# A change to a kernel

A Trainium2 kernel in Tile. Each change is traced through the code before it is run; then its result is given, and at the end why.

## The inputs

From the reference program:

~~~python
D_MODEL = 1024
BATCH = 1
SEQ = 512
DEPTH = 1
POOL_WINDOWS = (2, 4, 8, 16)
POOL_GROUPS = len(POOL_WINDOWS)
POOL_GROUP_W = 128
POOL_W = POOL_GROUPS * POOL_GROUP_W
N_HEADS = 8
HEAD_DIM = 64
N_KV_GROUPS = 2
HEADS_PER_GROUP = N_HEADS // N_KV_GROUPS
ATTN_W = N_HEADS * HEAD_DIM
KV_W = N_KV_GROUPS * HEAD_DIM
N_KV_SLOTS = 6
N_NSA_BRANCHES = 3
CMP_BLOCK = 32
CMP_STRIDE = 16
CMP_HIDDEN = 128
SEL_BLOCK = 64
N_SELECT = 16
WINDOW = 512
QUERY_CHUNK = 16
ROPE_THETA = 500000.0
ROT_DIM = HEAD_DIM // 4
N_MERGE = 2
D_FF = 2816
CONV_WIDTH = 3
IN_W = POOL_W + ATTN_W + N_KV_SLOTS * KV_W + N_HEADS * N_NSA_BRANCHES + N_MERGE * D_MODEL
RMS_EPS = 1e-6
NEG_INF = -1e30
SEL_FORCE = 1e9
kernel_name = "hybrid_pool_nsa_convffn"
_drawn_inputs = setup_inputs
def setup_inputs(seed: int = 0) -> dict:
    key = jax.random.key(seed)
    ks = jax.random.split(key, 20)
    f32 = jnp.float32
    def nrm(k, shape, s):
        return jax.random.normal(k, shape, f32) * s
    x = jax.random.normal(ks[0], (BATCH, SEQ, D_MODEL), f32)
    offsets = jax.random.randint(ks[1], (BATCH, 1), 0, 4096, dtype=jnp.int32)
    positions = (jnp.arange(SEQ, dtype=jnp.int32)[None, :] + offsets).astype(jnp.int32)
    return {
        "x": x,
        "positions": positions,
        "mix_norm_g": 1.0 + nrm(ks[2], (DEPTH, D_MODEL), 0.05),
        "w_in": nrm(ks[3], (DEPTH, D_MODEL, IN_W), D_MODEL ** -0.5),
        "q_norm_g": 1.0 + nrm(ks[4], (DEPTH, HEAD_DIM), 0.05),
        "k_norm_g": 1.0 + nrm(ks[5], (DEPTH, 3, HEAD_DIM), 0.05),
        "cmp_pe": nrm(ks[6], (DEPTH, 2, CMP_BLOCK, HEAD_DIM), 0.1),
        "cmp_w1": nrm(ks[7], (DEPTH, 2, CMP_BLOCK, HEAD_DIM, CMP_HIDDEN), (CMP_BLOCK * HEAD_DIM) ** -0.5),
        "cmp_w2": nrm(ks[8], (DEPTH, 2, CMP_HIDDEN, HEAD_DIM), CMP_HIDDEN ** -0.5),
        "pool_w": nrm(ks[9], (DEPTH, POOL_GROUPS, POOL_GROUP_W, POOL_GROUP_W), POOL_GROUP_W ** -0.5),
        "pool_scale": 1.0 + nrm(ks[10], (DEPTH, POOL_W), 0.1),
        "w_pool_out": nrm(ks[11], (DEPTH, POOL_W, D_MODEL), POOL_W ** -0.5),
        "w_nsa_out": nrm(ks[12], (DEPTH, ATTN_W, D_MODEL), ATTN_W ** -0.5),
        "w_out": nrm(ks[13], (DEPTH, D_MODEL, D_MODEL), D_MODEL ** -0.5),
        "ffn_norm_g": 1.0 + nrm(ks[14], (DEPTH, D_MODEL), 0.05),
        "w_up": nrm(ks[15], (DEPTH, D_MODEL, 2 * D_FF), D_MODEL ** -0.5),
        "conv_w": nrm(ks[16], (DEPTH, CONV_WIDTH, D_FF), CONV_WIDTH ** -0.5),
        "conv_b": nrm(ks[17], (DEPTH, D_FF), 0.01),
        "w_down": nrm(ks[18], (DEPTH, D_FF, D_MODEL), D_FF ** -0.5),
    }
def setup_inputs(seed=0):
    import zlib
    import numpy as np
    out = dict(_drawn_inputs(seed))
    spreads = {}
    factors = {'q_norm_g': 8.0, 'k_norm_g': 8.0, 'cmp_pe': 4.043, 'conv_b': 8.0}
    for name, (base, spread) in spreads.items():
        noise = np.random.default_rng([zlib.crc32(name.encode()), seed]).standard_normal(out[name].shape)
        drawn = base * np.exp(spread * noise) if base else spread * noise
        out[name] = jnp.asarray(drawn.astype(out[name].dtype))
    for name, factor in factors.items():
        out[name] = (out[name] * factor).astype(out[name].dtype)
    return out
~~~

## The kernel

This version passes the check below. Parts that the changes do not touch are left out, as marked.

~~~python
import math
from contextlib import ExitStack, contextmanager
import concourse.bass as bass
import concourse.tile as tile
from concourse import mybir
from concourse._compat import with_exitstack
F32 = mybir.dt.float32
F32R = mybir.dt.float32r
I32 = mybir.dt.int32
AF = mybir.ActivationFunctionType
ALU = mybir.AluOpType
AX = mybir.AxisListType.X
P = 128
T = 512
NT = 4
D = 1024
KD = 8
H = 8
DH = 64
NB = 31
FF = 2816
KF = 22
EPS = 1e-6
BIG = 1e30
INV = [1.0, 0.1939227432012558, 0.03760603070259094, 0.007292664609849453,
       0.0014142135623842478, 0.00027424818836152554, 5.3182957344688475e-05,
       1.0313385246263351e-05]
MAGIC = 12582912.0
# ... lines 29 to 31 left out
PAR = {}
# ... lines 33 to 37 left out
NPAR = _o
CST = {}
# ... lines 40 to 43 left out
NCST = CST["mask"][0]
PAGES = 56
RINGS = {"wraw": 3, "whi": 3, "wlo": 3}
PLAIN = 3
DIRECT = (0, 1, 3)
GROUPS = (0, 3, 7, 11, 14)
AT = (3, 8, 12, 16)
FILL = {f: (0, 0, 0, 0) for f in range(22)}
FILL.update({f: (0, 1, 0, 0) for f in range(3, 22)})
FILL[3] = (0, 4, 0, 0)
FILL.update({f: (0, 1, 1, 0) for f in range(8, 17)})
FILL.update({20: (0, 0, 0, 0), 21: (0, 0, 0, 0)})
TRIES = 12
RESERVE = 3
BASE = 5.0
LEAD = 0.1
SWITCH = 0.02
RATE = 331000.0
LANDS = (1.0, 1.0, 1.5, 1.5, 2.0, 2.0)
EXTRA = 0.7
TRIALS = ((0.6, RATE, 0.0), (1.0, RATE, 1.5), (1.6, RATE, 0.5), (1.0, 0.9 * RATE, 1.0))
AHEAD = 2
def _span(x):
    ap = [list(v) for v in x.ap]
    row = ap[0][0] or 1
    p0, f0 = divmod(x.offset, row) if ap[0][1] > 1 else (0, x.offset)
    lo = hi = f0
    for st, n in ap[1:]:
        if st < 0:
            lo += st * (n - 1)
        else:
            hi += st * (n - 1)
    return p0, p0 + ap[0][1], lo, hi + 1
def _cols(x):
    n = 1
    for _, c in list(x.ap)[1:]:
        n *= c
    return n
class Op:
    __slots__ = ("i", "eng", "calls", "cost", "tail", "land", "deps", "succ", "allocs", "tiles", "stream", "left",
                 "ready", "start", "fin", "due", "hand", "port")
    def __init__(self, i, eng, stream):
        self.i, self.eng, self.stream = i, eng, stream
        self.calls, self.cost, self.tail, self.land = [], 0.0, 0.0, 0
        self.deps, self.succ, self.allocs, self.tiles = set(), [], [], set()
        self.due, self.port = 0.0, False
class Engine:
    def __init__(self, plan, name):
        self.plan, self.name = plan, name
    def __getattr__(self, method):
        def call(*a, **kw):
            self.plan.note(self.name, method, a, kw)
        return call
class Plan:
    OUT = ("out", "accum_out", "ap")
    FIFO = ("wraw", "whi", "wlo")
    def __init__(self, nc, found):
        self.found, self.made, self.slot = found, [], {}
        self.real = {"PE": nc.tensor, "ACT": nc.scalar, "DVE": nc.vector, "POOL": nc.gpsimd, "SP": nc.sync}
        self.engines = [Engine(self, n) for n in ("PE", "ACT", "DVE", "POOL", "SP")]
        self.ops, self.tag, self.writes, self.reads, self.users = [], {}, {}, {}, {}
        self.caps, self.rank, self.count, self.psum, self.early = {}, {}, {}, set(), {}
        self.fine = set()
        self.stream, self.open, self.after = "m", None, []
        self.span, self.lead, self.base = [0, 0], LEAD, BASE
    def tile(self, pool, shape, dt, name, tag, bufs, psum=False):
        if self.found:
            if tag not in self.caps:
                for i in range(bufs):
                    pool.tile(self.found[2][tag, i], dt, name=tag, tag="%s.%d" % (tag, i), bufs=1)
            at = self.found[1][len(self.made)]
            t = pool.tile(list(shape), dt, name=name, tag="%s.%d" % (tag, at), bufs=1)
        else:
            t = pool.tile(list(shape), dt, name=name, tag=tag, bufs=bufs)
        n = t.tensor.name
        self.made.append((n, list(shape)))
        self.tag[n] = tag
        self.caps[tag] = bufs
        self.users[n] = []
        self.rank[n] = self.count.get(tag, 0)
        self.count[tag] = self.rank[n] + 1
        if psum:
            self.psum.add(n)
        return t
    @contextmanager
    def on(self, stream):
        old, self.stream = self.stream, stream
        yield
        self.stream = old
    @contextmanager
    def unit(self):
        self.open = "new"
        yield
        self.open = None
    @contextmanager
    def behind(self, *ops):
        old, self.after = self.after, list(ops)
        yield
        self.after = old
    def last(self):
        return self.ops[-1]
    def note(self, eng, method, a, kw):
        if self.open is None or self.open == "new":
            op = Op(len(self.ops), eng, self.stream)
            op.deps.update(o.i for o in self.after)
            self.ops.append(op)
            if self.open == "new":
                self.open = op
            if method == "transpose":
                op.cost += SWITCH
        else:
            op = self.open
            assert op.eng == eng
        outs = [a[0]] if a else []
        outs += [v for k, v in kw.items() if k in self.OUT and v is not None]
        ins = [v for v in a[1:] if hasattr(v, "tensor")]
        ins += [v for k, v in kw.items() if k not in self.OUT and hasattr(v, "tensor")]
        op.calls.append((method, a, kw))
        cost, tail, land = self.price(eng, method, outs, ins, a, kw)
        op.cost += cost
        op.port |= eng == "POOL" and method[:6] == "tensor" or eng == "DVE" and not any(
            x.tensor.name in self.psum for x in ins)
        op.tail = tail
        op.land = max(op.land, land)
        if kw.get("accum_op") is not None:
            ins.append(outs[0])
        for x, w in [(x, False) for x in ins] + [(x, True) for x in outs]:
            n = x.tensor.name
            if n not in self.tag:
                continue
            r = (0, 999, 0, 1 << 30) if n in self.psum and n not in self.fine else _span(x)
            past = list(self.writes.get(n, ()))
            if w:
                past += self.reads.get(n, ())
            for o, q in past:
                if o is not op and r[0] < q[1] and q[0] < r[1] and r[2] < q[3] and q[2] < r[3]:
                    op.deps.add(o.i)
            (self.writes if w else self.reads).setdefault(n, []).append((op, r))
            if not self.users[n]:
                op.allocs.append(n)
            if op not in self.users[n][-1:]:
                self.users[n].append(op)
    def price(self, eng, method, outs, ins, a, kw):
        n = max(_cols(x) for x in outs + ins)
        if method == "dma_start":
            x = outs[0]
            size = x.ap[0][1] * _cols(x) * 4 if hasattr(x, "ap") else 0
            return (0.87 if eng == "POOL" else 0.45), 0.0, size * (1.75 if kw.get("accum_op") is not None else 1.0)
        if eng == "PE":
            n = _cols(a[2])
            c = max(n / 2250.0 + (0.005 if n < 300 else 0.0), 0.109)
            return c * (2 if method == "matmul" and a[1].dtype == F32 else 1), 0.17, 0
        if eng == "ACT":
            c = 0.19 + n * 0.000835
            if any(_cols(x) == 1 for x in ins):
                c += 0.09
            if kw.get("accum_out") is not None:
                c += 0.19
            if a[2] in (AF.Sin,):
                c += 1.28
            return c, 0.0, 0
        if eng == "DVE":
            wide = [x for x in ins if _cols(x) > 1]
            if method == "tensor_tensor_reduce":
                return 0.24 + n * 0.00105, 0.0, 0
            if len(wide) > 1 or method == "tensor_reduce" or any(x.tensor.name in self.psum for x in wide):
                return 0.15 + n * (0.00105 if method != "scalar_tensor_tensor" else 0.00114), 0.0, 0
            return 0.2 + n * 0.00054, 0.0, 0
        if method == "memset":
            return 0.1 + n * 0.0008, 0.0, 0
        return 0.12 + n * 0.0023, 0.0, 0
    def run(self, key, reserve, land, rate=RATE, extra=EXTRA, fixed=None):
        ops = self.ops
        ahead = 0 if fixed else AHEAD
        engs = ("PE", "ACT", "DVE", "POOL", "SP")
        free = {t: [(0.0, "", i) for i in range(c)] for t, c in self.caps.items()}
        slot = self.slot if fixed else {}
        nxt = {t: 0 for t in self.FIFO}
        left = {n: len(u) for n, u in self.users.items()}
        clock = dict.fromkeys(engs, 0.0)
        port, now, line = [0.0, ""], [0.0], [0]
        queue = {e: [] for e in engs}
        count = dict.fromkeys(engs, 0)
        pool = {e: [] for e in engs}
        heads = {}
        for o in ops:
            o.left, o.ready, o.start, o.hand = len(o.deps), 0.0, None, []
            if o.eng == "PE":
                heads.setdefault(o.stream, []).append(o)
            elif not o.left:
                pool[o.eng].append(o)
        at = dict.fromkeys(heads, 0)
        done = {"m": 0.0, "f": 0.0}
        total = {s: sum(o.cost for o in l if s == "f" or self.span[0] <= o.i <= self.span[1]) for s, l in heads.items()}
        order = []
        def finish(o):
            for n in o.tiles:
                left[n] -= 1
                if not left[n]:
                    free[self.tag[n]].append((max(u.fin for u in self.users[n]) + 0.06, n, slot[n][1]))
            for s in o.succ:
                s.left -= 1
                s.ready = max(s.ready, o.start + o.cost if s.eng == o.eng and not o.land else o.fin + 0.06)
                if not s.left and s.eng != "PE":
                    pool[s.eng].append(s)
        def settle(limit):
            while True:
                act = [l for l in queue.values() if l and l[0][0] <= now[0]]
                t = min((l[0][0] for l in queue.values() if l and l[0][0] > now[0]), default=1e18)
                head = None
                if act:
                    l = min(act, key=lambda l: l[0][1])
                    if now[0] + l[0][1] * len(act) <= t:
                        t, head = now[0] + l[0][1] * len(act), l
                if t > limit:
                    return False
                for l in act:
                    l[0][1] -= (t - now[0]) / len(act)
                now[0] = t
                if head:
                    o = head.pop(0)[2]
                    o.fin = t + land + (extra if o.eng == "POOL" else 0.0)
                    finish(o)
                    return True
        def when(o):
            t, seen = o.ready, {}
            for n in o.allocs:
                g = self.tag[n]
                seen[g] = k = seen.get(g, 0) + 1
                f = free[g]
                if fixed:
                    past = [x[0] for x in f if x[1:] == slot[n]]
                    if not past:
                        return None
                    t = max(t, past[0])
                    continue
                if g in nxt and self.rank[n] != nxt[g] or n in self.early and self.early[n] != line[0]:
                    return None
                if len(f) < k + (0 if g != "pg" else ahead if n in self.early else reserve if o.stream == "f" else 0):
                    return None
                t = max(t, min(f)[0] if k == 1 else sorted(f)[k - 1][0])
            return max(t, clock[o.eng], port[0] if o.port and o.eng != port[1] else 0.0)
        def pick(e):
            if fixed:
                o = fixed[e][count[e]] if count[e] < len(fixed[e]) else None
                w = None if o is None or o.left else when(o)
                return None if w is None else (w, o)
            if e == "PE":
                best = None
                for s, l in heads.items():
                    if at[s] < len(l) and not l[at[s]].left:
                        w = when(l[at[s]])
                        if w is not None:
                            first = (done["m"] <= min(done["f"] + self.lead, 0.999)) == (s == "m")
                            w2 = max(w - 0.1, clock[e]) if first else w + 1e-6
                            if best is None or w2 < best[0]:
                                best = (w2, w, l[at[s]])
                return best and (best[1], best[2])
            c = [(when(o), o) for o in pool[e]]
            c = [x for x in c if x[0] is not None]
            if not c:
                return None
            m = min(x[0] for x in c)
            return min(((key[o.i], w, o.i, o) for w, o in c if w <= m + 0.12))[1::2]
        dirty = dict.fromkeys(engs, True)
        while len(order) < len(ops):
            best = None
            for e in engs:
                p = pick(e)
                if p and (best is None or p[0] < best[0]):
                    best = p
            if settle(best[0] if best else 1e17):
                continue
            if best is None:
                raise RuntimeError("no order found: %d of %d" % (len(order), len(ops)))
            w, o = best
            o.start = w
            clock[o.eng] = w + o.cost
            if o.port:
                port[:] = [w + o.cost, o.eng]
            o.fin = w + o.cost + o.tail
            if o.land:
                queue[o.eng].append([w + o.cost + 0.7, o.land / rate, o])
            count[o.eng] += 1
            if o.eng == "PE":
                at[o.stream] += 1
                if o.stream == "f" or self.span[0] <= o.i <= self.span[1]:
                    done[o.stream] += o.cost / total[o.stream]
            else:
                pool[o.eng].remove(o)
            for n in o.allocs:
                g = self.tag[n]
                f = free[g]
                past = [x for x in f if x[1:] == slot[n]][0] if fixed else min(f)
                slot[n] = past[1:]
                f.remove(past)
                for u in self.users.get(past[1], ()):
                    u.hand.append(o)
                if g in nxt:
                    nxt[g] += 1
                if n in self.early:
                    line[0] += 1
            order.append(o)
            if not o.land:
                finish(o)
        settle(1e17)
        while settle(1e17):
            pass
        self.slot = slot
        return order, max(clock.values())
    def dues(self, order):
        lost, end, due = 0.0, 0.0, {}
        for o in order:
            if o.eng == "PE":
                lost += max(0.0, o.start - end)
                end = o.start + o.cost
                due[o.i] = o.start - lost + self.base
        for o in reversed(order):
            d = due.get(o.i, 1e9)
            for s in o.succ + o.hand:
                d = min(d, s.due - 0.06 - (o.fin - o.start))
            o.due = d
    def search(self, tries, reserve):
        for n, u in self.users.items():
            for o in u:
                o.tiles.add(n)
        for o in self.ops:
            for d in o.deps:
                self.ops[d].succ.append(o)
        key = [float(o.i) for o in self.ops]
        best = None
        for i in range(tries):
            order, _ = self.run(key, reserve, LANDS[i % len(LANDS)])
            self.dues(order)
            key = [o.due for o in self.ops]
            fixed = {e: [o for o in order if o.eng == e] for e in ("PE", "ACT", "DVE", "POOL", "SP")}
            spans = sum(self.run(key, 0, *trial, fixed)[1] for trial in TRIALS)
            if best is None or spans < best[0]:
                best = (spans, [o.i for o in order], self.slot)
        size, at = {}, {n: x[1] for n, x in best[2].items()}
        for n, shape in self.made:
            home = self.tag[n], at.get(n, 0)
            if math.prod(shape) > math.prod(size.get(home, [0])):
                size[home] = shape
        for g, c in self.caps.items():
            for i in range(c):
                size.setdefault((g, i), size[g, 0])
        return best[1], [at.get(n, 0) for n, _ in self.made], size
    def emit(self):
        for i in self.found[0]:
            o = self.ops[i]
            for method, a, kw in o.calls:
                getattr(self.real[o.eng], method)(*a, **kw)
@with_exitstack
def hybrid_layer(ctx: ExitStack, tc: tile.TileContext, found, first, xT, pos, par, cst, poolw, w1, wa, wb, wf,
# ... lines 399 to 401 left out
    PE, ACT, DVE, POOL, SP = pl.engines
    sb = ctx.enter_context(tc.tile_pool(name="sb", bufs=1))
    ps = ctx.enter_context(tc.tile_pool(name="ps", bufs=1, space=bass.MemoryType.PSUM, reuse_waits="tile"))
    dr = ctx.enter_context(tc.tile_pool(name="dr", bufs=1, space=bass.MemoryType.DRAM))
    ctx.enter_context(tc.manual_schedule())
    def f32(ap):
        return ap.bitcast(F32)
    def page(name, shape=(P, T), dt=F32):
        return pl.tile(sb, shape, dt, name, "pg", PAGES)
    def soon(name, dt=F32):
        t = page(name, dt=dt)
        pl.early[t.tensor.name] = len(pl.early)
        return t
    def keep(name, shape, dt=F32, bufs=1):
        return pl.tile(sb, shape, dt, name, "t_" + name, bufs)
    def bank(tag, shape=(P, T)):
        return pl.tile(ps, shape, F32, tag, tag, {"mm": 2, "tr": 3, "av": 1, "sc": 1}[tag], psum=True)
    def split(dst_hi, dst_lo, src, scale=None):
        if scale is None:
            ACT.activation(dst_hi, src, AF.Copy)
            DVE.tensor_sub(dst_lo, src, f32(dst_hi))
        else:
            ACT.activation(dst_hi, src, AF.Copy, scale=scale)
            DVE.scalar_tensor_tensor(dst_lo, src, scale, f32(dst_hi), op0=ALU.mult, op1=ALU.subtract)
    def split_by_dma(hi, lo, x):
        ACT.activation(lo, x, AF.Copy, scale=-1.0)
        POOL.dma_start(lo, x, accum_op=ALU.add)
        ACT.activation(hi, x, AF.Copy)
    def ring(name, dt=F32):
        return pl.tile(sb, (P, 1024), dt, name, name, RINGS[name])
# ... lines 432 to 445 left out
    def flat(ap):
        return ap.rearrange("p k n -> p (k n)")
    def mm3(pt, wh, wl, xh, xl, k0, k1, koff=0, nk=None, first=0):
        nk = k1 if nk is None else nk
        for k in range(k0, k1):
            c = slice((k - koff) * P, (k - koff + 1) * P)
            with pl.unit():
                PE.matmul(pt, wh[:, c], xh[k], start=(k == first), stop=False)
                PE.matmul(pt, wh[:, c], xl[k], start=False, stop=False)
                PE.matmul(pt, wl[:, c], xh[k], start=False, stop=(k == nk - 1))
    def rsqrt(dst, v, tmp):
        y, a = dst, tmp
        DVE.tensor_copy(a, v.bitcast(I32))
        DVE.tensor_scalar(y.bitcast(I32), a, -0.5, 1597463007.0, op0=ALU.mult, op1=ALU.add)
        for _ in range(3):
            DVE.scalar_tensor_tensor(a, y, -0.5, y, op0=ALU.mult, op1=ALU.mult)
            DVE.tensor_mul(a, a, v)
            DVE.scalar_tensor_tensor(y, a, 1.5, y, op0=ALU.add, op1=ALU.mult)
# ... lines 464 to 469 left out
    def C(n):
        return cs[:, CST[n][0]:CST[n][1]]
    def R(n):
        return pr[:, PAR[n][0]:PAR[n][1]]
# ... lines 474 to 481 left out
    x0 = pl.tile(sb, (P, 8 + T), F32, "x0", "ptc", 1)
    mixg = x0[:, 0:8]
    POOL.memset(ones, 1.0)
    HALF = T // 2
# ... lines 486 to 496 left out
    def load_x(k):
        xr[k] = page("xr") if k else x0[:, 8:]
        if k:
            SP.dma_start(xr[k], xT[k])
    def round_a(k):
        wh, wl = wak[k]
        for a, b, s, e in ((xh, wh, k == 0, False), (xl, wh, False, False), (xh, wl, False, k == KD - 1)):
            for t in range(NT):
                st = a[k][:, t * P:(t + 1) * P]
                with pl.unit():
                    PE.matmul(psq[t], st, b[:, 0:512], start=s, stop=e)
                    PE.matmul(pskt[:, t // 2, t % 2], st, b[:, 512:768], start=s and t % 2 == 0, stop=e,
                              skip_group_check=True)
    def square_x(k):
        if k == 0:
            ACT.activation(acc, xr[k], AF.Square)
        else:
            sq = page("sq")
            ACT.activation(sq, xr[k], AF.Square)
            DVE.tensor_add(acc, acc, sq)
    rb = keep("rb", (P, T))
    def norm_rstd(acc_tile, dst, tag):
        pt = bank(tag)
        with pl.unit():
            for t in range(NT):
                PE.matmul(pt[:, t:t + 1], acc_tile[:, t * P:(t + 1) * P], ones[:, 0:1], start=True, stop=True)
        v = page("nrv", (P, 2, NT))
        DVE.tensor_scalar(v[:, 0], pt[:, 0:NT], 1.0 / D, EPS, op0=ALU.mult, op1=ALU.add)
        rsqrt(dst, v[:, 0], v[:, 1])
    def bcast_rstd(col, dst, tag):
        dg = page("diag", (P, NT, P))
        for t in range(NT):
            DVE.tensor_scalar_mul(dg[:, t], ident, col[:, t:t + 1])
        pt = bank(tag)
        with pl.unit():
            for t in range(NT):
                PE.matmul(pt[:, t * P:(t + 1) * P], ones, dg[:, t], start=True, stop=True)
        ACT.activation(dst, pt, AF.Copy)
    small = page("small", (P, 6, 48))
    load_x(0)
    for k in range(KD):
# ... lines 538 to 543 left out
        else:
            raw, wak[0] = ring("wraw"), (ring("whi", F32R), ring("wlo", F32R))
            for c in (slice(0, 512), slice(512, 768)):
                SP.dma_start(raw[:, c], wa[0][:, c])
                DVE.tensor_copy(wak[0][0][:, c], raw[:, c])
            cast = pl.last()
            for c in (slice(0, HALF), slice(HALF, T)):
                ACT.activation(xh[0][:, c], xr[0][:, c], AF.Copy, scale=mixg[:, 0:1])
# ... lines 552 to 569 left out
    A, KQ, KH, KL = (ang[:, i] for i in range(4))
# ... lines 571 to 609 left out
    for c, (k0, k1) in enumerate(((0, 3), (3, 6), (6, 8))):
        raw = ring("wraw")
        SP.dma_start(raw[:, :(k1 - k0) * 280], flat(wb[:, k0:k1]))
        for j in range(k1 - k0):
            home = ("pp", 10) if len(bw) < 5 else ("pt", 6)
            hi, lo = (pl.tile(sb, (P, 280), F32R, n, home[0], home[1]) for n in ("bh", "bl"))
# ... lines 616 to 640 left out
    def rope_on(x, tmp, idx, n):
        np_ = x.shape[0]
        ct = rope[:np_, 0, idx].rearrange("p a b -> p (a b)")
        for o, i in ((0, 1), (1, 0)):
            DVE.tensor_mul(tmp[:, :, o * 8:(o + 1) * 8], x[:, :, i * 8:(i + 1) * 8],
                           rope[:np_, 1, idx, o][:, None, :].to_broadcast([np_, n, 8]))
        DVE.tensor_mul(x[:, :, 0:16], x[:, :, 0:16], ct[:, None, :].to_broadcast([np_, n, 16]))
        DVE.tensor_add(x[:, :, 0:16], x[:, :, 0:16], tmp)
    def rope_qk(t):
        x, y = qp[t], kp[t]
        DVE.tensor_mul(x[:, :, 0:16], x[:, :, 0:16], gq[:, None, :].to_broadcast([P, 8, 16]))
        y4 = y.rearrange("p (b g) d -> p b g d", b=2)
        DVE.tensor_mul(y4, y4, gkv[:, 1:3][:, :, None, :].to_broadcast([P, 2, 2, DH]))
        tmp = page("rt", (P, 12, 16))
        rope_on(x, tmp[:, 0:8], t, 8)
        rope_on(y, tmp[:, 8:12], t, 4)
# ... lines 657 to 662 left out
    QT, KT = {}, {}
    def halves_of(dst, c, src):
        o = 64 - c
        ACT.activation(dst[c:c + 64], src, AF.Copy)
        DVE.tensor_sub(dst[o:o + 64], src, f32(dst[c:c + 64]))
# ... lines 668 to 695 left out
    def feature(i, hi, lo):
        wh, wl = weights(flat(wf[i]), 1024)
        pt = bank("mm")
        mm3(pt, wh, wl, hi, lo, 0, KD)
        return pt
    KC = {}
    gpy, thn = [None] * 8, [None] * 8
    tdr = [pl.tile(dr, (P, T), F32, "tdr", "tdr", 8) for _ in range(8)]
    gdr = [pl.tile(dr, (P, T), F32, "gdr", "gdr", 8) for _ in range(8)]
# ... lines 705 to 707 left out
    with pl.on("f"):
        for i in range(2):
# ... lines 710 to 715 left out
            for a in range(2):
# ... lines 717 to 719 left out
                KC[i, a] = pl.tile(sb, (P, 8, 2, 64), F32R, "kcs", ("ptc", "t_cst")[a], 1)
# ... lines 721 to 738 left out
        def gate(lst, f, base):
            pt = feature(base + f, xh, xl)
            lst[f] = page("th")
            DVE.tensor_mul(lst[f], pt, rb)
            ACT.activation(lst[f], lst[f], AF.Tanh, scale=0.5)
            if lst is thn:
                SP.dma_start(tdr[f], thn[f])
        def mix(gi):
            hi, lo = pooled[gi]
            pt = bank("mm")
            with pl.unit():
                PE.matmul(pt, pwh[:, gi], hi, start=True, stop=False)
                PE.matmul(pt, pwh[:, gi], lo, start=False, stop=False)
                PE.matmul(pt, pwl[:, gi], hi, start=False, stop=True)
            yh_, yl_ = page("yph", dt=F32R), page("ypl", dt=F32R)
            split(yh_, yl_, pt, pscale[:, gi:gi + 1])
            yph.append(yh_)
            ypl.append(yl_)
        def pool_out(c):
            wh, wl = weights(wpo[c].rearrange("p a k n -> p (a k n)"), 1024)
            for f in (2 * c, 2 * c + 1):
                o = (f % 2) * 512
                pt = bank("mm")
                mm3(pt, wh[:, o:o + 512], wl[:, o:o + 512], yph, ypl, 0, 4)
                DVE.scalar_tensor_tensor(gpy[f], gpy[f], 1.0, pt, op0=ALU.add, op1=ALU.mult)
                SP.dma_start(gdr[f], gpy[f])
# ... lines 765 to 799 left out
    for i in range(2):
        w1s = []
        for j in range(4):
            w1t = pl.tile(sb, (P, T), F32, "w1", "pp", 10)
# ... lines 804 to 830 left out
    def compress_out(i):
        pk = bank("tr")
        PE.matmul(pk[0:64, 0:64], chid[i].rearrange("p g n -> p (g n)"), w2[:, i], start=True, stop=True)
        return pk
    pk = compress_out(0)
# ... lines 836 to 844 left out
    rope_on(x, keep("kct", (64, 1, 24))[:, :, :16], 4, 1)
    ks = keep("kcsp", (64, 2, 2, DH), F32R)
    kx = x.to_broadcast([64, 2, DH])
    split(ks[:, 0], ks[:, 1], kx)
    pk = compress_out(1)
    vst = keep("vst", (P, 2, 2, P), F32R)
# ... lines 851 to 861 left out
    def compress_kt():
        pt = bank("tr")
        with pl.unit():
            for s in range(2):
                PE.transpose(pt[:, s * 64:(s + 1) * 64], f32(ks[:, s].rearrange("p a d -> p (a d)")),
                             ident[0:64, 0:64])
        ACT.activation(kcm_.rearrange("p g s n -> p s g n"), pt[:, 0:128].rearrange("p (s g n) -> p s g n", s=2, g=2), AF.Copy)
    cps, cst_ = {}, {}
    PTc = {g: pl.tile(sb, (P, 2, T), F32R, "ptc", "ptc", 1) for g in range(2)}
    def cmp_scores(g, r):
# ... lines 872 to 875 left out
        with pl.unit():
            for t in range(NT):
                for k in range(2):
                    PE.matmul(pt[:, t, k].rearrange("p s n -> p (s n)"), QT[r, t][:, 2 * g + k],
                              kcm_[:, g].rearrange("p s n -> p (s n)"), start=(t == 0 and k == 0),
                              stop=(t == NT - 1 and k == 1), skip_group_check=True)
        er = e[:, 8 * r:8 * r + 8].rearrange("p (t k) n -> p t k n", k=2)
        DVE.tensor_add(er, pt[:, :, :, 0], C("cmask").rearrange("p (t n) -> p t n", t=NT)[:, :, None]
# ... lines 884 to 898 left out
    def cmp_transpose(g):
        pts = [bank("tr", (P, NT, P)) for _ in range(2)]
        st = cst_[g].rearrange("p (r t k) a n -> p r t (k a n)", r=2, t=NT)
        with pl.unit():
            for r in range(2):
                for i in range(NT):
                    PE.transpose(pts[r][:, i], f32(st[:, r, i]), ident)
        for r in range(2):
            ACT.activation(PTc[g][:, r], pts[r].rearrange("p a b -> p (a b)"), AF.Copy)
# ... lines 908 to 910 left out
    def scores(h, i):
# ... lines 912 to 921 left out
        if n > 2:
            pp = [pl.tile(sb, (P, T), F32, "pp", "pp", 10)[:, :n * P].rearrange("p (j k) -> p j k", k=P) for _ in range(2)]
        else:
            x = pl.tile(sb, (P, T), F32, "pp", "pp", 10).rearrange("p (b j k) -> p b j k", b=2, k=P)
            pp = [x[:, b, :n] for b in range(2)]
        for b in range(2):
            DVE.tensor_tensor_reduce(out=pp[b], in0=pt[:, 0:n, b], in1=mask[:, NT - n:NT], scale=1.0,
                                     scalar=3.0e38, op0=ALU.add, op1=ALU.min, accum_out=sm[:, 0, b:b + 1])
        for b in range(2):
            ACT.activation(pp[b], pp[b], AF.Exp, bias=sm[:, 0, b:b + 1], scale=-1.0,
                           accum_out=sm[:, 1, b:b + 1])
        DVE.reciprocal(sm[:, 2], sm[:, 1])
        for b in range(2):
# ... lines 935 to 937 left out
    BLOCKS = (((0, 0), (0, 1), (0, 2), (0, 3)), ((1, 1), (1, 2), (1, 3)),
              (None, (3, 3), (2, 2), (2, 3)))
    PZ = [[page("pz", dt=F32R) for _ in range(2)] for _ in range(2)]
# ... lines 941 to 944 left out
    def transposes(h, *parts):
# ... lines 946 to 952 left out
        for (b, r), pt in zip(parts, pts):
            hi, lo = PZ[b] if r == 2 else (pl.tile(sb, (P, T), F32R, "pt", "pt", 6) for _ in range(2))
# ... lines 955 to 958 left out
    def av(h, b):
# ... lines 960 to 965 left out
        if b == 1:
            PE.matmul(o, vst[:, g, h // 2 % 2], PTc[g][:, h % 2], start=False, stop=False)
            parts = parts[::-1]
        for r, s, j, t0 in parts:
            n = 512 - t0
            v = vv[j][:, 2 * b + g]
            def low():
                PE.matmul(o[:, t0:], v.rearrange("p a d -> p (a d)"), lo[r][:, s:s + n], start=False, stop=False)
            if b == 1:
                low()
            PE.matmul(o[:, t0:], v.rearrange("p a d -> p (a d)"), hi[r][:, s:s + n],
                      start=(b == 0 and j == 0), stop=(b == 1 and j == 0))
            if b == 0:
                low()
    def av_out(h):
        o = po[h]
        c = h % 2
        tmp = keep("ot", (64, T))
        if c == 0:
            Oraw[h // 2] = keep("oraw", (P, T))
        x = Oraw[h // 2]
        ACT.activation(tmp[0:64], o[64:128], AF.Copy)
        DVE.tensor_add(x[c * 64:(c + 1) * 64], o[0:64], tmp[0:64])
        if c == 1:
            split(Oh[h // 2], Ol[h // 2], x)
# ... lines 991 to 999 left out
    extra[4, 0] = lambda: cmp_transpose(1)
    extra.update({(1, 2 + 4 * r): (lambda r=r: cmp_scores(1, r)) for r in range(2)})
    extra[2, 4] = lambda: cmp_softmax(1)
    for h in range(H):
        def nxt(i):
            if h + 1 < H:
                scores(h + 1, i)
        steps = (lambda: nxt(3), lambda: transposes(h, (0, 0), (0, 1), (0, 2)), lambda: nxt(2), lambda: None,
                 lambda: nxt(1), lambda: transposes(h, (1, 0), (1, 1), (1, 2)),
                 lambda: av(h, 0), lambda: nxt(0), lambda: av(h, 1), lambda: av_out(h))
        for si, step in enumerate(steps):
            step()
            if (h, si) in extra:
                extra[h, si]()
    tail = pl.last()
    pl.span[1] = tail.i
    turn = [0]
    def any_bank():
        turn[0] += 1
        return bank(("mm", "tr", "tr", "mm", "tr", "av")[turn[0] % 6])
    H2 = T // 2
    LO, HI = slice(0, H2), slice(H2, T)
    def sums_of(b1, b2):
        ta, tb = page("ta"), page("tb")
        DVE.tensor_sub(ta[:, :H2], b1[:, :H2], b1[:, H2:])
        DVE.scalar_tensor_tensor(ta[:, H2:], ta[:, :H2], -1.0, b2[:, H2:], op0=ALU.mult, op1=ALU.subtract)
        DVE.tensor_sub(tb[:, :H2], b2[:, H2:], b1[:, H2:])
        DVE.scalar_tensor_tensor(tb[:, H2:], ta[:, H2:], -1.0, b2[:, :H2], op0=ALU.mult, op1=ALU.subtract)
        return ta, tb
    def back(x):
        n = x.ap[1][1]
        return bass.AP(tensor=x.tensor, offset=x.offset + n - 1, ap=[list(x.ap[0]), [-1, n]])
    def product(bank_, a, b, k0, nk=4):
        ah, al = a
        bh, bl = b
        for k in range(nk):
            c = slice(k * P, (k + 1) * P)
            with pl.unit():
                for j, (w, x) in enumerate(((ah, bh), (ah, bl), (al, bh))):
                    PE.matmul(back(bank_[:, :H2]), w[:, c], back(x(k)), start=k0 and k == 0 and j == 0,
                              stop=k == nk - 1 and j == 2, skip_group_check=True)
    def raws(w, row, first, second, when):
        r1, r2 = soon("r1")[:, :w], soon("r2")[:, :w]
        with pl.behind(*when):
            SP.dma_start(r1, first)
            SP.dma_start(r2, second)
        return w, row, r1, r2
    def raws_of(i):
        if i < KF:
            return raws(512, flat(wup[i, 0]), flat(wup[i, 1, :, 0:4]), flat(wup[i, 1, :, 4:8]), begun[-1:])
        i -= KF
        if i < 4:
            return raws(512, flat(wdz[2 * i]), flat(wdz[2 * i + 1, :, 0:4]), flat(wdz[2 * i + 1, :, 4:8]), begun[-1:])
    ahead = []
    def seven(i, pre=False):
        if not ahead:
            ahead.append(raws_of(i))
        w, row, r1, r2 = ahead.pop()
        if pre:
            rl, rh = soon("ra"), soon("rb")
# ... lines 1060 to 1067 left out
        def pair():
            return soon("sh", F32R)[:, :w], soon("sl", F32R)[:, :w]
        def summed(x):
            lo, hi = soon("sl", F32R)[:, :w], soon("sh", F32R)[:, :w]
            split_by_dma(hi, lo, x)
            return hi, lo
# ... lines 1074 to 1080 left out
            a11, a12 = (tuple(q[:, i * w:(i + 1) * w] for q in a1) for i in range(2))
        s3 = soon("s3")[:, :w]
        DVE.tensor_add(s3, rl, r1)
        h5 = summed(r2)
        DVE.tensor_add(r1, r1, r2)
        h3 = summed(s3)
        DVE.tensor_add(rl, rl, r1)
        h1 = summed(r1)
        h2 = pair()
        split(*h2, rl)
        DVE.tensor_add(rh, rh, rl)
        h4 = summed(rh)
        return [a11, a12, h1, h2, h3, h4, h5]
    def seven_into(o0, o1, w, mv, nk, done, last):
        a11, a12, h1, h2, h3, h4, h5 = w
        bx, by = any_bank(), any_bank()
        def add(o, half, b, c):
            (DVE.tensor_add if c > 0 else DVE.tensor_sub)(o[:, half], o[:, half], b[:, :H2])
        product(bx, a11, mv(0, 0), True, nk)
        ACT.activation(by[:, :H2], bx[:, :H2], AF.Copy)
        if last:
            last()
        def rest():
            bq = any_bank()
            product(bq, h1, mv(2, 0), True, nk)
            add(o1, HI, bq, -1)
            product(by, h2, mv(2, 1), False, nk)
            add(o0, HI, by, 1)
            product(bx, a12, mv(1, 0), False, nk)
            add(o0, LO, bx, 1)
            done(0, LO)
            product(by, h3, mv(3, 0), False, nk)
            add(o1, HI, by, -1)
            done(1, HI)
            product(bq, h4, mv(1, 1), False, nk)
            add(o0, HI, bq, 1)
            done(0, HI)
            def end():
                product(by, h5, mv(3, 1), False, nk)
                add(o1, LO, by, -1)
                done(1, LO)
            return end
        return rest()
    mh, ml, nots = [None] * KD, [None] * KD, []
    for c in (0, 2, 1, 3):
        wh, wl = weights(wno[c].rearrange("p a k n -> p (a k n)"), 1024, "v")
        for f in (2 * c, 2 * c + 1):
            o = (f % 2) * 512
            pt = any_bank()
            mm3(pt, wh[:, o:o + 512], wl[:, o:o + 512], Oh, Ol, 0, 4)
            nots.append(pl.last())
            m = page("tn")
            with pl.behind(tail):
# ... lines 1134 to 1146 left out
    def take(f):
        gh[f], gl[f] = page("gh", dt=F32R), page("gl", dt=F32R)
        split(gh[f], gl[f], x2[f], ffng[:, f:f + 1])
        if f:
            sq = page("sq")
            ACT.activation(sq, x2[f], AF.Square)
            DVE.tensor_add(acc, acc, sq)
        else:
            ACT.activation(acc, x2[f], AF.Square)
    begun, pre = [], {}
    for p in range(4):
        if p == 2:
            begun.append(tail)
            pre[PLAIN] = seven(PLAIN, True)
        for f in (p, p + 4):
            x2[f] = pl.tile(sb, (P, T), F32, "x2", "pp", 10)
# ... lines 1163 to 1166 left out
            mm3(pt, wh, wl, mh, ml, 0, KD)
            tail = pl.last()
            DVE.scalar_tensor_tensor(x2[f], pt, 0.5, x2[f], op0=ALU.mult, op1=ALU.add)
            take(f)
# ... lines 1171 to 1175 left out
    tt, t2 = ([x[:, 0], x[:, 1], y] for x, y in
              ((pl.tile(sb, (P, 2, T), F32R, "th", n, 1), pl.tile(sb, (P, T), F32R, "th", "t_" + m, 1))
               for n, m in (("ptc", "vst"), ("t_cst", "mask"))))
    tt.append(page("th", dt=F32R))
    t3 = [pl.tile(sb, (P, T), F32R, n, "t_" + n, 1) for n in ("oraw", "ot")]
    b11 = [[pl.tile(sb, (P, T), F32R, "nh", "pt", 6) for _ in range(2)] for _ in range(2)]
    def halves(k):
# ... lines 1183 to 1188 left out
        nh[k + 4] = pl.tile(sb, (P, T), F32R, "nh", "pt", 6) if k < 2 else page("nh", dt=F32R)
        nl[k + 4] = pl.tile(sb, (P, T), F32R, "nl", "pp", 10) if k < 2 else page("nl", dt=F32R)
        split_by_dma(nh[k + 4], nl[k + 4], u[1])
        for i, x in enumerate(sums_of(*u)):
            th[k, i] = tt[k] if i == 0 else t2[k] if k < 3 else t3[0]
            tl[k, i] = page("tl", dt=F32R) if k or i else t3[1]
            (split_by_dma if i else split)(th[k, i], tl[k, i], x)
    def conv(f, g, pg):
        t = page("ft")
        ACT.activation(t, pg, AF.Identity, scale=convw[:, f, 2:3], bias=convb[:, f:f + 1])
        DVE.scalar_tensor_tensor(t[:, 1:], g[:, :T - 1], convw[:, f, 1:2], t[:, 1:], op0=ALU.mult, op1=ALU.add)
        DVE.scalar_tensor_tensor(t[:, 2:], g[:, :T - 2], convw[:, f, 0:1], t[:, 2:], op0=ALU.mult, op1=ALU.add)
        ACT.activation(t, t, AF.Silu)
        return t
    zh, zl, ylast = {}, {}, {}
    LAST = GROUPS[-1]
    def split_y(f, y):
        ylast[f] = y
        if f >= LAST and f % 2 == 0:
            q = page("yq", dt=F32R)
            yh[f], yl[f] = q[:, LO], q[:, HI]
            split(yh[f], yl[f], y[:, LO])
            return
# ... lines 1212 to 1218 left out
    def movy(i, half):
        c = slice(half * H2, (half + 1) * H2)
        if i < 2:
            return tuple((lambda k, q=q: q[LAST + 2 * k + i][:, c]) for q in (yh, yl))
        return tuple((lambda k, q=q: q[k, i - 2][:, c]) for q in (zh, zl))
    def up_plain(f):
        pts = []
        for s in range(2):
            wh, wl = weights(flat(wup[f, s]), 1024, "v" if f in DIRECT else "d")
            pt = any_bank()
            if f == 0 and s == 1:
                mm3(pt, wh, wl, gh, gl, 0, 5, nk=KD)
                bcast_rstd(rstd2, rb, "tr")
            mm3(pt, wh, wl, gh, gl, 5 if f == 0 and s == 1 else 0, KD)
            pts.append(pt)
            if s == 0:
                begun.append(pl.last())
            if f == 0 and s == 0:
                norm_rstd(acc, rstd2, "tr")
        pg, pv = pts
# ... lines 1239 to 1244 left out
    def mov(i, half):
        if i == 0:
            return (lambda k: nh[k]), (lambda k: nl[k])
        if i == 1:
            return tuple((lambda k, q=q: q[k + 4][:, half * H2:(half + 1) * H2]) for q in (nh, nl))
        return tuple((lambda k, q=q: q[k, i - 2][:, half * H2:(half + 1) * H2]) for q in (th, tl))
    held, fills = [], []
    def finish():
        while held:
            held.pop(0)()
    def fill(n, free=False):
        for _ in range(n):
            if fills:
                fills.pop(0)(free)
    def dn_group(g):
# ... lines 1260 to 1262 left out
        def load(c):
            box[c] = weights(wdn[c, :, 2 * P * a0:2 * P * a1], 2 * n * P, "v")
        def part(pt, c, a, k0, k1):
            wh, wl = box[c]
            s = slice(a * n * P, (a + 1) * n * P)
            mm3(pt, wh[:, s], wl[:, s], yh, yl, a0 + k0, a0 + k1, koff=a0, nk=a1, first=a0)
        def one(c, a, free):
            if a == 0:
                load(c)
            pt = any_bank() if free else bank("sc", (P, 2, T))[:, 0]
            part(pt, c, a, 0, n)
            DVE.tensor_add(x2[2 * c + a], pt, x2[2 * c + a])
        def both(free):
            load(0)
            pts = any_bank(), any_bank()
            for k0, k1 in ((0, n - 1), (n - 1, n)):
                for a in range(2):
                    part(pts[a], 0, a, k0, k1)
            for a in range(2):
                DVE.tensor_add(x2[a], pts[a], x2[a])
# ... lines 1283 to 1287 left out
    def up_fast(f, n1, n2, n3):
        a11, a12, h1, h2, h3, h4, h5 = pre.get(f) or seven(f)
        bx, by, bq = any_bank(), any_bank(), any_bank()
        half = [page("u1")]
        u2, u3 = half[0][:, :H2], half[0][:, H2:]
        g, y = page("fg"), page("y")
        product(bx, a11, mov(0, 0), True)
        begun.append(pl.last())
        ACT.activation(by[:, :H2], bx[:, :H2], AF.Copy)
        more = list(held)
        del held[:]
        if more:
            more[0]()
        fill(n1, f == PLAIN)
        product(by, h2, mov(2, 1), False)
        ACT.activation(u2, by[:, :H2], AF.Copy)
        if more:
            more[1]()
        fill(n3)
        product(bq, h1, mov(2, 0), True)
        product(bx, a12, mov(1, 0), False)
        ACT.activation(g[:, :H2], bx[:, :H2], AF.Copy)
        fill(n2)
        product(by, h3, mov(3, 0), False)
        ACT.activation(u3, by[:, :H2], AF.Copy)
        DVE.tensor_add(y[:, H2:], bq[:, :H2], u3)
        def end1():
            product(by, h5, mov(3, 1), False)
            DVE.tensor_copy(y[:, :H2], by[:, :H2])
        def end2():
            product(bq, h4, mov(1, 1), False)
            DVE.tensor_add(g[:, H2:], bq[:, :H2], u2)
            t = conv(f, g, g)
            DVE.scalar_tensor_tensor(y, y, -1.0, t, op0=ALU.mult, op1=ALU.mult)
            split_y(f, y)
        held.extend((end1, end2))
    for f in range(KF):
        if f in AT:
            dn_group(AT.index(f))
        fill(FILL[f][0], True)
        if f < PLAIN:
            up_plain(f)
        else:
            up_fast(f, *FILL[f][1:])
        if f == 0:
            for k in range(4):
                halves(k)
    fill(1, True)
    finish()
    fill(9, True)
    def put(f, c):
        if f > 5:
            SP.dma_start(out[f, :, c], x2[f][:, c])
        elif c == (LO if f % 2 else HI):
            SP.dma_start(out[f], x2[f])
    last = None
    for p in range(4):
        w7 = seven(KF + p)
        last = seven_into(x2[2 * p], x2[2 * p + 1], w7, movy, 4, lambda i, c, p=p: put(2 * p + i, c), last)
    last()
    if found is None:
        return pl.search(TRIES, RESERVE)
    pl.emit()
_INS = ["first", "xT", "pos", "par", "cst", "poolw", "w1", "wa", "wb", "wf", "wpo", "wno", "wout", "wup", "wdn", "wdz"]
def _layout(x, positions, mix_norm_g, w_in, q_norm_g, k_norm_g, cmp_pe, cmp_w1, cmp_w2, pool_w,
# ... lines 1353 to 1356 left out
    A = {}
# ... lines 1358 to 1365 left out
    def cols(a, n):
        return f(a)[0].reshape(n, P).T
    def stack2(a):
        return a.reshape(16, 2, DH, -1).transpose(1, 2, 0, 3).reshape(P, 16, -1)
# ... lines 1370 to 1402 left out
    def tiles(w):
        k, m = w.shape
        return w.reshape(k // P, P, m // P, P).transpose(2, 1, 0, 3)
# ... lines 1406 to 1416 left out
def kernel(**inputs):
# ... lines 1418 to 1424 left out
    for _ in range(2):
        nc = _bacc.Bacc("TRN2", target_bir_lowering=False, num_devices=1)
        args = [nc.dram_tensor(n, a.shape, _mybir.dt.from_np(a.dtype), kind="ExternalInput").ap()
                for n, a in arrays.items()]
        args.append(nc.dram_tensor("out", (KD, P, T), F32, kind="ExternalOutput").ap())
# ... lines 1430 to 1432 left out
    got = r.results[0]["out"].reshape(D, T).T
    return _np.ascontiguousarray(got)[None]
~~~

## The check

Each version is built for the chip and then run in the instruction-level simulator with its race detector on. The run must end, and the outputs must be finite and agree with the reference within bounds. A version can fail by a data race, a semaphore race, a deadlock, NaN or inf, wrong values, a read of memory that it has not written, or a refusal by the build. The simulator fills memory that was never written with NaN and refuses most reads of bytes that still belong to an earlier tile. Tile gives a tile its slot at its first write; tiles of one tag take their slots in the order in which the code first writes them, while other ready work may be reordered; a deadlock over slots is found when the kernel is built.

## Change 1, to the kernel above

~~~diff
--- before.py
+++ after.py
@@ -175,11 +175,10 @@
             past = list(self.writes.get(n, ()))
             if w:
                 past += self.reads.get(n, ())
-            for o, q in past:
-                if o is not op and r[0] < q[1] and q[0] < r[1] and r[2] < q[3] and q[2] < r[3]:
-                    op.deps.add(o.i)
+            met = [o for o, q in past if r[0] < q[1] and q[0] < r[1] and r[2] < q[3] and q[2] < r[3]]
+            op.deps.update(o.i for o in met if o is not op)
             (self.writes if w else self.reads).setdefault(n, []).append((op, r))
-            if not self.users[n]:
+            if not met and n not in op.allocs:
                 op.allocs.append(n)
             if op not in self.users[n][-1:]:
                 self.users[n].append(op)
@@ -193,22 +192,23 @@
             n = _cols(a[2])
             c = max(n / 2250.0 + (0.005 if n < 300 else 0.0), 0.109)
             return c * (2 if method == "matmul" and a[1].dtype == F32 else 1), 0.17, 0
+        few = sum(_cols(x) == 1 for x in ins)
         if eng == "ACT":
-            c = 0.19 + n * 0.000835
-            if any(_cols(x) == 1 for x in ins):
-                c += 0.09
-            if kw.get("accum_out") is not None:
-                c += 0.19
+            c = 0.19 + n * 0.00085 + 0.095 * few
             if a[2] in (AF.Sin,):
                 c += 1.28
-            return c, 0.0, 0
+            if kw.get("accum_out") is not None:
+                return 0.30 + n * 0.0008, 0.2, 0
+            over = 0.115 if any(x.tensor.name in self.psum for x in ins) else 0.1
+            return c - over, over, 0
         if eng == "DVE":
             wide = [x for x in ins if _cols(x) > 1]
-            if method == "tensor_tensor_reduce":
-                return 0.24 + n * 0.00105, 0.0, 0
+            c = 0.155 + 0.06 * few
             if len(wide) > 1 or method == "tensor_reduce" or any(x.tensor.name in self.psum for x in wide):
-                return 0.15 + n * (0.00105 if method != "scalar_tensor_tensor" else 0.00114), 0.0, 0
-            return 0.2 + n * 0.00054, 0.0, 0
+                c += n * 0.00105
+            else:
+                c += n * 0.00054
+            return c - 0.085, 0.085, 0
         if method == "memset":
             return 0.1 + n * 0.0008, 0.0, 0
         return 0.12 + n * 0.0023, 0.0, 0
@@ -217,7 +217,7 @@
         ahead = 0 if fixed else AHEAD
         engs = ("PE", "ACT", "DVE", "POOL", "SP")
         free = {t: [(0.0, "", i) for i in range(c)] for t, c in self.caps.items()}
-        slot = self.slot if fixed else {}
+        slot, got = self.slot if fixed else {}, set()
         nxt = {t: 0 for t in self.FIFO}
         left = {n: len(u) for n, u in self.users.items()}
         clock = dict.fromkeys(engs, 0.0)
@@ -243,7 +243,7 @@
                     free[self.tag[n]].append((max(u.fin for u in self.users[n]) + 0.06, n, slot[n][1]))
             for s in o.succ:
                 s.left -= 1
-                s.ready = max(s.ready, o.start + o.cost if s.eng == o.eng and not o.land else o.fin + 0.06)
+                s.ready = max(s.ready, o.fin + 0.06 if s.eng != o.eng or o.land else o.start + o.cost if o.eng == "PE" else o.fin + 0.035)
                 if not s.left and s.eng != "PE":
                     pool[s.eng].append(s)
         def settle(limit):
@@ -268,6 +268,8 @@
         def when(o):
             t, seen = o.ready, {}
             for n in o.allocs:
+                if n in got:
+                    continue
                 g = self.tag[n]
                 seen[g] = k = seen.get(g, 0) + 1
                 f = free[g]
@@ -332,6 +334,9 @@
             else:
                 pool[o.eng].remove(o)
             for n in o.allocs:
+                if n in got:
+                    continue
+                got.add(n)
                 g = self.tag[n]
                 f = free[g]
                 past = [x for x in f if x[1:] == slot[n]][0] if fixed else min(f)
@@ -1029,10 +1034,10 @@
     def back(x):
         n = x.ap[1][1]
         return bass.AP(tensor=x.tensor, offset=x.offset + n - 1, ap=[list(x.ap[0]), [-1, n]])
-    def product(bank_, a, b, k0, nk=4):
+    def product(bank_, a, b, k0, nk=4, ks=None):
         ah, al = a
         bh, bl = b
-        for k in range(nk):
+        for k in ks or range(nk):
             c = slice(k * P, (k + 1) * P)
             with pl.unit():
                 for j, (w, x) in enumerate(((ah, bh), (ah, bl), (al, bh))):
@@ -1102,9 +1107,15 @@
             last()
         def rest():
             bq = any_bank()
-            product(bq, h1, mv(2, 0), True, nk)
-            add(o1, HI, bq, -1)
-            product(by, h2, mv(2, 1), False, nk)
+            if last:
+                product(bq, h1, mv(2, 0), True, nk)
+                add(o1, HI, bq, -1)
+                product(by, h2, mv(2, 1), False, nk)
+            else:
+                for ks in (range(nk - 1), (nk - 1,)):
+                    product(bq, h1, mv(2, 0), True, nk, ks)
+                    product(by, h2, mv(2, 1), False, nk, ks)
+                add(o1, HI, bq, -1)
             add(o0, HI, by, 1)
             product(bx, a12, mv(1, 0), False, nk)
             add(o0, LO, bx, 1)
~~~

### Trace

**Step 1. Hunks in order.**
- `note`: the dependency loop becomes `met`. `op.allocs` gains tile `n` for each op whose access meets no earlier access, no longer only for the tile's first user. The test runs for tiles of every tag.
- `price`: new costs and tails for ACT and DVE, used only by the planner.
- `run`: `got` is a set of tiles that already hold a slot. `finish` gives a later ready time to same-engine successors off PE.
- `when` and the placing loop skip tiles in `got`.
- `product` gains `ks`.
- `seven_into`: when `last` is None (p = 0), the products into `bq` and `by` are interleaved as k = 0..2, then k = 3.

**Step 2. Are any dependencies lost in `note`?** The old condition was `o is not op` plus four overlap tests. The new code applies the same four tests in `met`, then `op.deps.update(o.i for o in met if o is not op)`. `past` is still built before the current access is appended. The sets are identical, so no edge disappears.

**Step 3. Who may take a slot now?** Take `raw` at k = 0, with DMAs to `raw[:, 0:512]` and `raw[:, 512:768]`. The spans are [0,512) and [512,768), so the second has `met` empty. Formerly only the first DMA had the tile in `allocs`, and the second had no edge to it, so the planner could place the second before the slot was counted as taken. Now both carry it, and whichever is placed first takes the slot. A later cast reads [0,512), meets the first write and is not an allocator. This matches a slot being given at the first write in emitted order.

**Step 4. Could a read become the allocator?** For reads, `past` holds writes only. An initialised read overlaps a write and so has `met` nonempty. F32, F32R and I32 views are all 4 bytes wide, so `bitcast` keeps `_span` units. With `accum_op`, `ins.append(outs[0])` in `split_by_dma` reads `lo`, which the preceding ACT copy wrote over the same span. Inside a unit, a second call that overlaps the op itself has `met` = [op], and the op already carries the tile. A disjoint second call is caught by `n not in op.allocs`. No printed read allocates.

**Step 5. Is a slot taken twice or released early?** Placing the first allocator runs `got.add(n)`, removes one entry from `free` and, for FIFO tags, does `nxt[g] += 1` once. A second allocator hits `continue` in both `when` and the placing loop. `line[0] += 1` also happens once per early tile. Release is through `left[n]`, initialised to `len(u)` over all users, so the second DMA must be finished before the slot returns. The ring of three `wraw` entries therefore cannot be handed on between the two halves. For FIFO tags the `rank[n] != nxt[g]` test precedes placement, so rank order holds whichever half comes first.

**Step 6. Replays with `fixed`.** `got` is a fresh set per run, while `slot` is `self.slot`. `past` matches `(previous holder, index)`, and rewriting `slot[n] = past[1:]` writes the same value. If another engine's half is placed first, the holder chain per slot is unchanged. The searched order is a witness that the constraints are acyclic, so a replay can always advance. `search`'s printed body stores `self.slot` and the order.

**Step 7. Can the search run dry ("no order found")?** A tile may now be taken by a partial write that is ready before the code's first write. Tags with one slot are the sharp place: `ptc` serves `x0`, `KC[i, 0]`, `PTc[0]`, `PTc[1]` and `tt`. `PTc[1]` is written only after `cmp_transpose(1)` at `extra[4, 0]`, a PE unit behind head 0 to 3's work in stream "m"; `PTc[0][:, r]` comes from `cmp_transpose(0)`. PE keeps each stream's order through `at[o.stream]`, so a swap needs data not yet computed. The writes of `KC` are in left-out lines, and two of its tiles compete for the tag; that ordering cannot be closed from print. The risk existed for first users before, and is moderately wider now.

**Step 8. Prices.** The smallest DVE cost is 0.155 − 0.085 = 0.07 plus n terms, and ACT gives 0.19 − 0.115 = 0.075 plus n terms: both positive. The tails enter `o.fin`. `few` uses `_cols` over `ins`, legal for each engine that passes there. These figures change the order, but edges and slot chains still constrain it, and Tile places the real waits from accesses; no semaphore is hand-written.

**Step 9. Does a new order disturb PSUM written bits?** `ACT.activation(by[:, :H2], bx[:, :H2], AF.Copy)` seeds `by`, followed by matmuls with start False. As the Trainium skill states on PSUM, engine writes leave the bits alone, so columns 0..255 must have bits set by an earlier holder. `bcast_rstd` leaves only its last 128 columns set (each start clears the bank), and `norm_rstd` leaves one. Both take "tr" at f = 0. Assuming one `any_bank` per left-out product, turns 18 to 23 serve f = 0..2: mm, tr, tr, mm, tr, av. The first fast step has `bx` 24 = mm, `by` 25 = tr, `bq` 26 = tr. The `mm` bank was last filled across 512 columns by a plain product. Two full "tr" tiles (20 and 22) follow the two narrow ones, and `min(f)` takes the earliest freed of three slots, so the narrow banks are normally refilled before any "tr" seed. The proof depends on release order, but no concrete stale bank is found.

**Step 10. The interleave at p = 0.** nk = 4: `range(3)` is truthy and gives k = 0,1,2; `(3,)` gives k = 3. For `bq`, start is true only at k = 0, j = 0. For `by`, `k0` is False throughout. On the second call k = 3 neither restarts. Stop falls at k = 3, j = 2 for each. Twelve matmuls per bank, each once. Two open groups share a bank? `bq` and `by` are separate live tiles of full bank size, so `bq`'s start cannot clear `by`'s bits.

**Step 11. Order around it.** `by` is seeded by ACT before; the whole-bank span makes the first `by` matmul depend on that copy. `add(o1, HI, bq, -1)` now follows all `bq` units and its read depends on each. `add(o0, HI, by, 1)` follows k = 3 of `by`, the same partial state as before. Operands are `mv(2,0)` and `mv(2,1)`, halves of `zh`/`zl`, written before through `finish()`. For p = 1..3 `last` is the previous `end`, hence the old branch.

**Step 12. Space.** `home` sizes are the largest shape held per slot, bounded by `bufs` times the tag's maximum; buffer counts are unchanged.

**Step 13. Weighing.** No fault is certain. The riskiest access is a partial write that takes a slot ahead of the code's first write; `got` with `left[n]` covering all users closes it. What remains is that the new order fails in the search or meets an unprinted hazard. The forecast is a pass.

Verdict before the run: it passes the check (chance of passing: 88 in 100).

### Result

The version passed the check.

## Why change 1 passed

A near version deadlocked:

~~~text
DeadlockException: Deadlock detected!
Tile tb_1596 (needed by I-7432, InstTensorScalarPtr from kernel.py::397) is waiting for a slot of tag 'pg.43' of pool 'sb' (bufs=1); all of that tag's slots are held by ta_1595.
Tile r1_1660 (needed by I-7573, InstDMACopy from kernel.py::397) is waiting for a slot of tag 'pg.25' of pool 'sb' (bufs=1); all of that tag's slots are held by sh_1608.
If the tiles on a line above must be live at the same time, raise bufs= for their tag or give some of them another tag.
  line 1437, in kernel: with _tile.TileContext(nc) as tc:
~~~

From that version to this one:

~~~diff
--- before.py
+++ after.py
@@ -176,9 +176,8 @@
             if w:
                 past += self.reads.get(n, ())
-            for o, q in past:
-                if o is not op and r[0] < q[1] and q[0] < r[1] and r[2] < q[3] and q[2] < r[3]:
-                    op.deps.add(o.i)
+            met = [o for o, q in past if r[0] < q[1] and q[0] < r[1] and r[2] < q[3] and q[2] < r[3]]
+            op.deps.update(o.i for o in met if o is not op)
             (self.writes if w else self.reads).setdefault(n, []).append((op, r))
-            if not self.users[n]:
+            if not met and n not in op.allocs:
                 op.allocs.append(n)
             if op not in self.users[n][-1:]:
@@ -219,5 +218,5 @@
         engs = ("PE", "ACT", "DVE", "POOL", "SP")
         free = {t: [(0.0, "", i) for i in range(c)] for t, c in self.caps.items()}
-        slot = self.slot if fixed else {}
+        slot, got = self.slot if fixed else {}, set()
         nxt = {t: 0 for t in self.FIFO}
         left = {n: len(u) for n, u in self.users.items()}
@@ -270,4 +269,6 @@
             t, seen = o.ready, {}
             for n in o.allocs:
+                if n in got:
+                    continue
                 g = self.tag[n]
                 seen[g] = k = seen.get(g, 0) + 1
@@ -334,4 +335,7 @@
                 pool[o.eng].remove(o)
             for n in o.allocs:
+                if n in got:
+                    continue
+                got.add(n)
                 g = self.tag[n]
                 f = free[g]
~~~

The place most likely to break is a tile filled by two writes that share no dependency. In `sums_of`, `DVE.tensor_sub(tb[:, :H2], ...)` and the `scalar_tensor_tensor` into `tb[:, H2:]` touch disjoint columns, so no edge orders them. The second also reads `ta[:, H2:]`.

In the near version `if not self.users[n]` charges the slot of `tb` to the first writer in code only. The search may then place the second writer while `tb` holds no slot, and later give `tb` a slot that `ta` has left. Tile, however, needs the slot at whichever write is emitted first. The message fits this: `tb_1596`, needed by I-7432, an InstTensorScalarPtr, waits for 'pg.43' held by `ta_1595`. I-7432 is likely the write of `tb[:, H2:]`, and the two tiles are likely one call's pair. `r1_1660`, waiting on `sh_1608`, is likely a consequence.

Here `if not met and n not in op.allocs` makes every non-overlapping writer an allocator, and `got` lets the first one placed take the slot once. The planned holder then matches the emitted order. The deciding rule, a slot at the first write, is Tile's as the check states it. The untouched kernel has the same first-user line; likely its old prices, ready times and product order gave an order that avoided the inversion.

On a chip. No chip run of this version is shown, and a pass in the simulator leaves that open.

The trace in hindsight. The forecast was right. Step 3 decided it: two disjoint writes without an edge, and a slot formerly counted only at the first user in code. Step 5 closed it with `got` and `left[n]`, and step 13 named the same access as the riskiest. The trace used `raw` as its example; the deadlock fell on `tb` in `sums_of`, by the same mechanism. Steps 7 and 9 rested on left-out lines: the `KC` writes, the assumed count of `any_bank` calls, and a release order called normal. The pass settles for the simulator that an order was found, that no slot cycle arose, and that no stale bits spoiled the values.

To carry over. When a planner assigns slots before emission, check that every write which could be emitted first, including one to disjoint columns with no edge to the others, can claim the slot. A change to the planner's prices or ready times, or to the order of the work, may expose an order in which a later write in code goes first.
